# A change to a kernel

A Trainium2 kernel in raw Bass. Each change is traced through the code before it is run; then its result is given, and at the end why.

## The inputs

From the reference program:

~~~python
D_MODEL = 1024
BATCH = 1
SEQ = 256
DEPTH = 1
RET_HEADS = 4
RET_QK_DIM = 128
RET_V_DIM = 256
RET_CHUNK = 128
RET_QK_W = RET_HEADS * RET_QK_DIM
RET_V_W = RET_HEADS * RET_V_DIM
NA_HEADS = 8
NA_HEAD_DIM = 64
NA_W = NA_HEADS * NA_HEAD_DIM
GRID_W = 64
NA_WIN_ROWS = 8
NA_WIN_COLS = 16
NA_Q_BLOCK_COLS = 16
NA_K_BLOCK_COLS = 32
NA_REL_ROWS = 2 * NA_WIN_ROWS - 1
NA_REL_COLS = 2 * NA_WIN_COLS - 1
D_FF = 2816
RMS_EPS = 1e-6
ROPE_BASE = 10000.0
NEG_INF = -1e30
MIX_SPLITS = (RET_QK_W, RET_QK_W, RET_V_W, RET_V_W, NA_W, NA_W, NA_W, D_MODEL, D_MODEL)
MIX_IN_W = sum(MIX_SPLITS)
DEPTH_2 = 2
N_MIXERS = 2
N_A = (DEPTH_2 + 1) // 2
N_B = DEPTH_2 // 2
WIDTH = 3 * D_MODEL // 2
LRU_HEADS = 12
LRU_BLOCK = WIDTH // LRU_HEADS
CONV_A = 4
CONV_B = 3
LRU_C = 8.0
NORM_EPS = 1e-6
_drawn_inputs = setup_inputs
def setup_inputs(seed=0):
    out = dict(first_inputs(seed))
    for name, value in second_inputs(seed + 1).items():
        if name != "x":
            out[name + "_2"] = value
    return out
def setup_inputs(seed=0):
    import zlib
    import numpy as np
    out = dict(_drawn_inputs(seed))
    spreads = {}
    factors = {'na_rel_bias': 8.0,
     'ffn2_post_norm': 3.031,
     'norm_g_2': 3.491,
     'a_conv_b_2': 3.123,
     'a_gate_b_2': 8.0,
     'final_g_2': 2.836}
    for name, (base, spread) in spreads.items():
        noise = np.random.default_rng([zlib.crc32(name.encode()), seed]).standard_normal(out[name].shape)
        drawn = base * np.exp(spread * noise) if base else spread * noise
        out[name] = __import__('jax').numpy.asarray(drawn.astype(out[name].dtype))
    for name, factor in factors.items():
        out[name] = (out[name] * factor).astype(out[name].dtype)
    return out
~~~

## The kernel

This version passes the check below. Parts that the changes do not touch are left out, as marked.

~~~python
from contextlib import ExitStack
import numpy as np
import concourse.bass as bass
from concourse import mybir
F32 = mybir.dt.float32
F32R = mybir.dt.float32r
ALU = mybir.AluOpType
ACT = mybir.ActivationFunctionType
P = 128
S = 256
T = S // P
DM = 1024
KD = DM // P
# ... lines 14 to 29 left out
UNIT = 512
GROUP = 4 * UNIT
RING = 6
# ... lines 33 to 35 left out
FIRST_GROUP = {name: sum(n for _, n in STAGES[:i]) for i, (name, _) in enumerate(STAGES)}
GROUPS = dict(STAGES)
ACC_READERS = {"f1_in": "V" * 2, "f1_out": "V", "mix_in": "AVVVVVVVVAAAA", "na_out": "V", "mix_out": "V",
               "f2_in": "V" * 2, "f2_out": "V", "a_in": "AA", "a_out": "V", "b_in": "V" * 2, "b_out": "V"}
ACC_ORDER = "".join(ACC_READERS.values())
FIRST_ACC = {}
for _name in ACC_READERS:
    FIRST_ACC[_name] = sum(len(v) for k, v in ACC_READERS.items() if k in FIRST_ACC)
FILL_COUNTS = [("f1_in", 2), ("t1", 4), ("rq", 2), ("rk", 2), ("rs", 4), ("rp", 4),
               ("yret", 4), ("merged", 4), ("t2", 4), ("f2_in", 2), ("t3", 4),
               ("a_in", 4), ("t4", 4), ("b_in", 12)]
FIRST_FILL = {name: sum(n for _, n in FILL_COUNTS[:i]) for i, (name, _) in enumerate(FILL_COUNTS)}
SPLIT_COUNTS = [("f1_in", 2), ("t1", 4), ("yret", 4), ("merged", 4), ("t2", 4),
                ("f2_in", 2), ("t3", 4), ("gate", 6), ("t4", 4), ("b_in", 12)]
FIRST_SPLIT = {name: sum(n for _, n in SPLIT_COUNTS[:i]) for i, (name, _) in enumerate(SPLIT_COUNTS)}
WARM = 4
STRAIGHT, CHUNKS = 4, 18
CHUNKS_BEFORE = {"f1_in": 0, "f2_in": CHUNKS}
A_STRAIGHT, A_PAIRS = 4, 8
B_STRAIGHT, B_PAIRS = 4, 20
RELEASE = []
for _name, _n in STAGES:
    for _g in range(_n):
        if _name in CHUNKS_BEFORE and _g >= STRAIGHT:
            RELEASE.append(("chunk", CHUNKS_BEFORE[_name] + _g - STRAIGHT + 1))
        elif _name == "a_in" and _g >= A_STRAIGHT:
            RELEASE.append(("pair", _g - A_STRAIGHT + 1))
        elif _name == "b_in" and _g >= B_STRAIGHT:
            RELEASE.append(("b_half", 2 * (_g - B_STRAIGHT + 1)))
        elif _name == "mix_in" and _g in (4, 6):
            RELEASE.append(("acc0", FIRST_ACC[_name] + _g // 2 + 1))
        elif _name.endswith("_in") and _g % 2 or _name.endswith("_out") and _g == _n - 1:
            if _name == "ret_out":
                RELEASE.append(("ret", T))
            else:
                RELEASE.append(("acc", FIRST_ACC[_name] + (_g // 2 if _name.endswith("_in") else 0) + 1))
        else:
            RELEASE.append(("used", 1 + sum(kind == "used" for kind, _ in RELEASE)))
NORMS = [(0, False, 0.0, None), (1, True, 0.5, "f1_out"), (2, True, 1.0, "mix_out"), (3, True, 0.5, "f2_out"),
         (4, False, 1.0, "a_out"), (5, False, 1.0, "b_out")]
NEXT_GROUP = [FIRST_GROUP[name] for name in ("f1_in", "mix_in", "f2_in", "a_in", "b_in")] + [NG]
class Chain:
    def __init__(self, engine, semaphore):
        self.engine, self.semaphore, self.base, self.n = engine, semaphore, 0, 0
    def __call__(self, instruction):
# ... lines 81 to 87 stand in the diff
        cursor = [base]
        def at(name, shape, dt, offset):
            return nc.alloc_sbuf_tensor_at(name, shape, dt, offset=offset)
        def sb(name, shape, dt=F32):
            size = 4 * int(np.prod(shape[1:]))
            size += -size % 32
            tensor = at(name, shape, dt, cursor[0])
            cursor[0] += size
            return tensor
        def sem(name):
            return ctx.enter_context(nc.semaphore(name))
        w_lo = at("w_lo", [P, RING, GROUP], F32R, cursor[0])
        raw = sb("raw", [P, RING, GROUP])
        w_hi = sb("w_hi", [P, RING, GROUP], F32R)
        xT = sb("xT", [P, KD, 2, S], F32R)
        xT_hi, xT_lo = xT[:, :, 0], xT[:, :, 1]
        x = sb("x", [P, T, DM])
        gains_at = cursor[0]
# ... lines 106 to 112 stand in the diff
        conv_ab = sb("conv_ab", [P, CH])
        conv_b = sb("conv_b", [P, CH, 3])
        gate_b = sb("gate_b", [P, CH, 2])
        logit = sb("logit", [P, 2 * RH + CH])
        ls = [sb(f"ls{i}", [P, 2 * RH + CH]) for i in range(5)]
        lrate = sb("lrate", [P, CH])
        lrate_half = sb("lrate_half", [P, CH])
        eps1 = sb("eps1", [P, 1])
        eps4 = sb("eps4", [P, 1])
        zero = sb("zero", [P, 1])
        spare = sb("spare", [P, 1])
        sumsq = sb("sumsq", [P, 4])
        std = sb("std", [P, 4])
        rstd = sb("rstd", [P, 4])
        rstd0 = sb("rstd0", [P, T])
        half_sums = sb("half_sums", [P, 2])
        half_bias = sb("half_bias", [P, 1])
        ret_sumsq = sb("ret_sumsq", [P, T, RH])
        ret_std = sb("ret_std", [P, T, RH])
        ret_rstd = sb("ret_rstd", [P, T, RH])
        neg_max = sb("neg_max", [P, UNITS])
        prob_sum = sb("prob_sum", [P, UNITS])
        prob_rec = sb("prob_rec", [P, UNITS])
        area = cursor[0] + (base - cursor[0]) % 1024
# ... lines 137 to 145 stand in the diff
        prod = at("prod", [P, 2, T, 256], F32, area + 47104)
        gate_c = at("gate_c", [P, 2, S], F32, area + 51200)
        prod_c = at("prod_c", [P, 2, S], F32, area + 53248)
        warm = at("warm", [P, P + 256], F32, area + 63488)
        rstd0_diag = at("rstd0_diag", [P, T, P], F32, area + 65536)
        rstd0_row = at("rstd0_row", [P, S], F32, area + 66560)
        nqT = at("nqT", [P, UNITS, P], F32, area)
        nkT = at("nkT", [P, NH // 2, S], F32, area + 8192)
        nv = at("nv", [P, T, NH * ND], F32, area + 12288)
        yretT_hi = at("yretT_hi", [P, KD, S], F32R, area)
        yretT_lo = at("yretT_lo", [P, KD, S], F32R, area + 24576)
        rqT = at("rqT", [P, RH, S], F32, area + 16384)
        rkT = at("rkT", [P, RH, S], F32, area + 20480)
        m_ret = at("m_ret", [P, T, DM], F32, area + 16384)
        rv_hi = at("rv_hi", [P, T, RH * RV], F32R, area + 24576)
        rv_lo = at("rv_lo", [P, T, RH * RV], F32R, gains_at)
        ynaT_hi = at("ynaT_hi", [P, NH // 2, S], F32R, area + 12288)
        ynaT_lo = at("ynaT_lo", [P, NH // 2, S], F32R, temp_at + 4096)
        decay = at("decay", [P, RH, T, S], F32, area + 32768)
        decay_lo = at("decay_lo", [P, RH, T, S], F32R, area + 32768)
        decay_hi = [at(f"decay_hi{h}", [P, T, S], F32R, place)
                    for h, place in enumerate((area + 53248, area + 55296, area, area + 2048))]
        m_na = at("m_na", [P, T, DM], F32, area + 32768)
        nqk_part = at("nqk_part", [P, T, 2, S], F32, area + 40960)
        y_ret = at("y_ret", [P, T, RH * RV], F32, area + 40960)
        nv_b = [at(f"nv_b{b}", [P, NH * ND], F32, place)
                for b, place in enumerate((area + 49152, area + 51200, area + 64512, temp_at + 2048))]
        stage = at("stage", [P, T, 512], F32, area + 53248)
        rot_b = at("rot_b", [P, T, 512], F32, area + 57344)
        dist = at("dist", [P, 2, T, S], F32, temp_at + 4096)
        bias_raw = at("bias_raw", [P, 2, GR, KB], F32, area + 61440)
        bias_m = at("bias_m", [P, 2, GR, KB], F32, area + 62464)
        neg_s = at("neg_s", [P, 2, P], F32, area + 63488)
        prob = at("prob", [P, 2, P], F32, temp_at)
        probT = at("probT", [P, 2, P], F32, temp_at + 1024)
        u = at("u", [P, CH, S], F32, area)
        ri = at("ri", [P, CH, 2, S], F32, area + 12288)
        av = at("av", [P, CH, S], F32, area + 36864)
        gate_w = at("gate_w", [P, CH, 2, P], F32, area + 51200)
        a_stage = [at("a_stage0", [P, T, 512], F32, area + 63488), at("a_stage1", [P, T, 512], F32, temp_at)]
        yg_0 = at("yg_0", [P, 4, 512], F32, temp_at)
        yg_4 = at("yg_4", [P, 2, 512], F32, area + 63488)
        yg = [yg_0[:, n] for n in range(4)] + [yg_4[:, n] for n in range(2)]
        yT_hi = at("yT_hi", [P, CH, S], F32R, area + 51200)
        yT_lo = at("yT_lo", [P, CH, S], F32R, area + 12288)
        x_scaled = at("x_scaled", [P, 2, DM // 2], F32, area + 24576)
        squares = at("squares", [P, 2, DM // 2], F32, area + 28672)
        b_gate = at("b_gate", [P, T, 256], F32, area)
        b_prod = at("b_prod", [P, 2, T, 256], F32, area + 2048)
        b_conv = at("b_conv", [P, S], F32, area + 6144)
        b_parts = at("b_parts", [P, 2, 2, S], F32, area + 32768)
        b_y = at("b_y", [P, 2, S], F32, area + 7168)
        acc = ctx.enter_context(nc.psum_tensor("acc", [P, T, 2, UNIT], F32))
        aux = ctx.enter_context(nc.psum_tensor("aux", [P, 4, UNIT], F32))
        landed = [sem(f"landed{i}") for i in range(RING)]
        warm_set = sem("warm_set")
        rstd0_ready = sem("rstd0_ready")
        rstd0_diag_ready = sem("rstd0_diag_ready")
        rstd0_row_full = sem("rstd0_row_full")
        rstd0_row_ready = sem("rstd0_row_ready")
        half_hi, half_lo = sem("half_hi"), sem("half_lo")
        hi_done = sem("hi_done")
        lo_done = sem("lo_done")
        group_used = sem("group_used")
        acc_full = [sem(f"acc_full{t}") for t in range(T)]
        acc_free_act = [sem(f"acc_free_act{t}") for t in range(T)]
        acc_free_dve = [sem(f"acc_free_dve{t}") for t in range(T)]
        gate_ready = [sem(f"gate_ready{t}") for t in range(T)]
        gate_chunk_full = sem("gate_chunk_full")
        chunk_full = sem("chunk_full")
        gate_part = sem("gate_part")
        up_part = sem("up_part")
        gate_summed = sem("gate_summed")
        up_summed = sem("up_summed")
        silu_ready = sem("silu_ready")
        prod_ready = sem("prod_ready")
        chunk_hi = sem("chunk_hi")
        chunk_lo = sem("chunk_lo")
        bank_full = sem("bank_full")
        bank_hi = sem("bank_hi")
        bank_free = sem("bank_free")
        consts_in = sem("consts_in")
        x_landed = [sem(f"x_landed{t}") for t in range(T)]
        turned_landed = [sem(f"turned_landed{j}") for j in range(KD // 2)]
        unit_landed = [sem(f"unit_landed{j}") for j in range(2)]
        unit_hi, unit_lo = sem("unit_hi"), sem("unit_lo")
        first_hi, turned_hi = sem("first_hi"), sem("turned_hi")
# ... lines 233 to 239 stand in the diff
        sqrt_loaded = sem("sqrt_loaded")
        x_ready = sem("x_ready")
        xn_ready = sem("xn_ready")
        act_step = sem("act_step")
        dve_step = sem("dve_step")
        pool_step = sem("pool_step")
        eps_set = sem("eps_set")
        ls_neg = sem("ls_neg")
        ls_exp = sem("ls_exp")
        decay_arg = sem("decay_arg")
        decay_done = sem("decay_done")
        rv_hi_done = sem("rv_hi_done")
        decay_hi_done, decay_lo_done = sem("decay_hi_done"), sem("decay_lo_done")
        dist_in_s = sem("dist_in_s")
        bias_in_s = [sem(f"bias_in{i}") for i in range(2)]
        bias_ready = sem("bias_ready")
        pad_set = sem("pad_set")
        rot_done = sem("rot_done")
        s_full = sem("s_full")
        s_reduced = sem("s_reduced")
        p_ready = sem("p_ready")
        pT_full = sem("pT_full")
        pT_copied = sem("pT_copied")
        p_scaled = sem("p_scaled")
        nv_spread = sem("nv_spread")
        nqk_copied = sem("nqk_copied")
        o_full = sem("o_full")
        y_hi = sem("y_hi")
        y_taken = sem("y_taken")
        ret_sq = sem("ret_sq")
        ret_std_s = sem("ret_std_s")
        y_ret_ready = sem("y_ret_ready")
        ret_acc_full = sem("ret_acc_full")
        merged_ready = sem("merged_ready")
        gate_w_in_s = sem("gate_w_in_s")
        conv_head = sem("conv_head")
        g_full = sem("g_full")
        g_taken = sem("g_taken")
        iu_ready = sem("iu_ready")
        et_ready = sem("et_ready")
        pair_full = sem("pair_full")
        pair_taken = sem("pair_taken")
        gate_tanh_ready = sem("gate_tanh_ready")
        q_ready = sem("q_ready")
        y_low = sem("y_low")
        mult_ready = sem("mult_ready")
        yg_ready = sem("yg_ready")
        b_half_full = sem("b_half_full")
        b_part_copied = sem("b_part_copied")
        b_gate_summed = sem("b_gate_summed")
        b_gate_silu = sem("b_gate_silu")
        b_summed = sem("b_summed")
        b_y_ready = sem("b_y_ready")
        half_full = sem("half_full")
        x_half_ready = sem("x_half_ready")
        x_scaled_ready = sem("x_scaled_ready")
        half_summed = sem("half_summed")
        half_bias_ready = sem("half_bias_ready")
        last_rstd = sem("last_rstd")
        last_out_act = sem("last_out_act")
        last_out_dve = sem("last_out_dve")
        stored = sem("stored")
        def wait_acc_free(pe, t, n):
            a = ACC_ORDER[:n].count("A")
            v = n - a
            if a:
                pe.wait_ge(acc_free_act[t], a)
            if v:
                pe.wait_ge(acc_free_dve[t], v)
        def act_frees(t, instruction):
            instruction.then_inc(acc_free_act[t], 1)
        def pair_bank(b):
            return acc[:, b % 4 // 2, b % 2]
        block = ctx.enter_context(nc.Block())
# ... lines 314 to 320 stand in the diff
                for b in range(NB):
                    for r in range(GR):
# ... lines 323 to 331 stand in the diff
            for j in range(2, KD // 2):
                load_turned(j)
            for g in range(1, 3):
                for half, done in enumerate((part_landed[g - 1], landed[g])):
                    part = slice(half * GROUP // 2, (half + 1) * GROUP // 2)
                    sp.dma_start(raw[:, g, part], weights[g - 1][:, part]).then_inc(done, 16)
            sp.dma_start(raw[:, 3, :], weights[2]).then_inc(landed[3], 16)
            for t in range(T):
                sp.dma_start(x[:, t], x_in[t * P:(t + 1) * P, :]).then_inc(x_landed[t], 16)
            for g in range(4, RING):
                sp.dma_start(raw[:, g, :], weights[g - 1]).then_inc(landed[g], 16)
            for g in range(RING, NG):
                kind, n = RELEASE[g - RING]
                sp.wait_ge({"used": group_used, "acc": acc_full[1], "acc0": acc_full[0], "ret": ret_acc_full, "pair": pair_full, "b_half": b_half_full,
                            "chunk": chunk_full}[kind], n)
                sp.dma_start(raw[:, g % RING, :], weights[g - 1]).then_inc(landed[g % RING], 16)
                if g - RING == FIRST_GROUP["mix_in"] + 1:
                    spread_nv()
            for h in range(2):
                sp.wait_ge(xn_ready, 2 * 2 * 5 + h + 1)
                part = slice(h * DM // 2, (h + 1) * DM // 2)
                sp.dma_start(out[0:P, part], tmp[:, 0, part]).then_inc(stored, 16)
            sp.wait_ge(last_out_dve, 1)
            sp.dma_start(out[P:2 * P, DM // 2:], tmp[:, 1, DM // 2:]).then_inc(stored, 16)
            sp.wait_ge(stored, 16 * 2 * T)
        @block.gpsimd
        def _(pool):
            g = nc.gpsimd
            step = Chain(pool, pool_step)
            g.memset(ident[:], 1.0).then_inc(ones_set, 1)
            pool.wait_ge(ones_set, 1)
            g.affine_select(ident[:], ident[:], pattern=[[1, P]], base=0, channel_multiplier=-1,
                            compare_op=ALU.is_equal, fill=0.0).then_inc(ident_ready, 1)
            g.memset(eps1[:], EPS).then_inc(eps_set, 1)
            g.memset(eps4[:], 4 * EPS).then_inc(eps_set, 1)
            g.memset(zero[:], 0.0).then_inc(eps_set, 1)
            def load_gains(n, post, pre):
                if post is not None:
                    pool.dma_start(gain_post[:], gains[post:post + 1, :].partition_broadcast(P)).then_inc(gains_in, 16)
                pool.dma_start(gain_pre[:], gains[pre:pre + 1, :].partition_broadcast(P)).then_inc(gains_in, 16)
            pool.wait_ge(landed[3], 16)
            for dst, src in ((colmask, colmask_in), (conv_a, conv_a_in), (conv_ab, conv_ab_in),
                             (conv_b, conv_b_in), (gate_b, gate_b_in), (rot, rot_in)):
                pool.dma_start(dst[:], src).then_inc(consts_in, 16)
            pool.dma_start(logit[:, 0:2 * RH], decay_in.partition_broadcast(P)).then_inc(consts_in, 16)
            pool.dma_start(logit[:, 2 * RH:], lam_in).then_inc(consts_in, 16)
            pool.wait_ge(landed[5], 16)
            load_gains(1, 1, 2)
            def load_bias(s):
                if s >= 2:
                    pool.wait_ge(bias_ready, s - 1)
                pool.dma_start(bias_raw[:, s % 2], bias_in[s]).then_inc(bias_in_s[s % 2], 16)
# ... lines 384 to 386 left out
            pool.dma_start(dist[:], dist_in).then_inc(dist_in_s, 16)
# ... lines 388 to 416 left out
            pool.dma_start(gate_w[:], gate_w_in).then_inc(gate_w_in_s, 16)
# ... lines 418 to 428 left out
        def _(act):
# ... lines 430 to 432 left out
            def round_group(g):
                act.wait_ge(landed[g % RING], 16 * (g // RING + 1))
                a.activation(w_hi[:, g % RING], raw[:, g % RING], ACT.Copy).then_inc(hi_done, 1)
# ... lines 436 to 458 left out
                    else:
                        act.wait_ge(acc_free_dve[t], ACC_ORDER[:FIRST_ACC[stage_name] + 1].count("V"))
                    root(t, 1)
                def parts(t):
                    if n == 5:
                        return
                    for h in range(2):
                        take_hi(f"t{n}", 2 * t + h, xT_hi[:, 4 * h:4 * h + 4, t * P:(t + 1) * P], 2 * t + h,
                                source=aux[:, 2 * t + h].rearrange("p (c q) -> p c q", c=4))
                after = NEXT_GROUP[n]
                round_to(after + 2)
                first(0)
                second(0)
                round_to(after + 3)
                parts(0)
                first(1)
                round_to(after + 4)
                second(1)
                parts(1)
            def load_sqrt():
                a.activation(spare[:], zero[:], ACT.Sqrt).then_inc(sqrt_loaded, 1)
                loads[0] += 1
                act.wait_ge(sqrt_loaded, loads[0])
            loads = [0]
            def opening():
                def token_sums(t):
                    act.wait_ge(x_landed[t], 16)
                    step(a.activation(prod[:].rearrange("p a t n -> p (a t n)"), x[:, t], ACT.Square,
                                      accum_out=sumsq[:, 2 + t:3 + t]))
                    a.activation(std[:, 2 + t:3 + t], sumsq[:, 2 + t:3 + t], ACT.Sqrt, bias=eps1[:], scale=1.0 / DM)\
                        .then_inc(pre_std, 1)
                def x_hi(j):
                    act.wait_ge(turned_landed[j], 16)
                    for e in range(2):
                        k = 2 * j + e
                        a.activation(xT_hi[:, k, :], x_turned[:, j, e], ACT.Identity, scale=gain0[:, k:k + 1])\
                            .then_inc(turned_hi, 1)
                def round_unit(j):
                    act.wait_ge(unit_landed[j], 16)
                    part = slice(j * UNIT, (j + 1) * UNIT)
                    a.activation(w_hi[:, 0, part], raw[:, 0, part], ACT.Copy).then_inc(unit_hi, 1)
                def round_half(g, half):
                    part = slice(half * GROUP // 2, (half + 1) * GROUP // 2)
                    act.wait_ge(part_landed[g - 1] if g and half == 0 else landed[g], 16)
                    a.activation(w_hi[:, g, part], raw[:, g, part], ACT.Copy)\
# ... lines 504 to 510 stand in the diff
                x_hi(3)
                round_half(1, 0)
                round_half(1, 1)
                round_half(2, 0)
                round_half(2, 1)
                split[0] = 3
# ... lines 517 to 523 stand in the diff
            def swiglu(which, normed):
                st = f"{which}_in"
                g0, c0, f0 = FIRST_GROUP[st], FIRST_ACC[st], FIRST_FILL[st]
                prods0 = ACC_ORDER[:c0].count("V")
                def silu(j, par, t):
                    act.wait_ge(acc_full[t], c0 + 1 + j)
                    if not (isinstance(j, int) and j == 0 and prods0 == 0):
                        act.wait_ge(acc_free_dve[t], prods0 + j)
                    if prods0 == 0:
                        if isinstance(j, int) and j == 0:
                            act.wait_ge(rstd0_ready, T)
                        a.activation(silu_g[:, t], acc[:, t, par, 0:256], ACT.Silu, scale=rstd0[:, t:t + 1])\
                            .then_inc(gate_ready[t], 1)
                    else:
                        a.activation(silu_g[:, t], acc[:, t, par, 0:256], ACT.Silu).then_inc(gate_ready[t], 1)
                def hidden_hi(j, par):
                    act.wait_ge(bank_full, f0 + 1 + j)
                    dst = hT_hi[:, bass.ds(2 * j, 2), :] if not isinstance(j, int) else hT_hi[:, 2 * j:2 * j + 2, :]
                    a.activation(dst, aux[:, par].rearrange("p (c q) -> p c q", c=2), ACT.Copy).then_inc(bank_hi, 1)
                c_before = CHUNKS_BEFORE[st]
                def gate_second_part(n):
                    act.wait_ge(gate_chunk_full, c_before + n + 1)
                    if n >= 2:
                        act.wait_ge(chunk_lo, c_before + n - 1)
                    a.activation(gate_c[:, n % 2], acc[:, n % 2, 0, S:2 * S], ACT.Copy).then_inc(gate_part, 1)
                def up_second_part(n):
                    act.wait_ge(chunk_full, c_before + n + 1)
                    a.activation(prod_c[:, n % 2], acc[:, n % 2, 1, S:2 * S], ACT.Copy).then_inc(up_part, 1)
                def chunk_silu(n):
                    act.wait_ge(gate_summed, c_before + n + 1)
                    a.activation(gate_c[:, n % 2], gate_c[:, n % 2], ACT.Silu).then_inc(silu_ready, 1)
                def chunk_round(n):
                    act.wait_ge(prod_ready, c_before + n + 1)
                    a.activation(hT_hi[:, STRAIGHT + n, :], prod_c[:, n % 2], ACT.Copy).then_inc(chunk_hi, 1)
                if g0 == 0:
                    silu(0, 0, 0)
                    round_to(g0 + 5)
                    silu(0, 0, 1)
                    silu(1, 1, 0)
                else:
                    silu(0, 0, 0)
                    silu(1, 1, 0)
                    round_to(g0 + 5)
                    silu(0, 0, 1)
                round_to(g0 + 6)
# ... lines 569 to 824 left out
        def _(dve):
# ... lines 826 to 828 left out
            def low_group(g, slot):
                dve.wait_ge(hi_done, g + 1)
                v.tensor_tensor(w_lo[:, slot], raw[:, slot], w_hi[:, slot].bitcast(F32), ALU.subtract)\
# ... lines 832 to 836 left out
            def low_half(g, half):
                assert split[0] == g
# ... lines 839 to 843 left out
                i = v.tensor_tensor(w_lo[:, slot, part], raw[:, slot, part], w_hi[:, slot, part].bitcast(F32),
# ... lines 845 to 863 left out
                        dve.wait_ge(gains_in, (32, 64, 96, 112, 128)[n - 1])
                    if post:
                        dve.wait_ge(post_std, 2 * posts[n] + t + 1)
                        step(v.reciprocal(rstd[:, t:t + 1], std[:, t:t + 1]))
                        if n == 1:
                            step(v.tensor_tensor(rstd[:, t:t + 1], rstd[:, t:t + 1], rstd0[:, t:t + 1], ALU.mult))
                        i = v.scalar_tensor_tensor(tmp[:, t], acc[:, t].rearrange("p h n -> p (h n)"),
                                                   rstd[:, t:t + 1], gain_post[:], ALU.mult, ALU.mult)
                        i.then_inc(acc_free_dve[t], 1)
                        dve.wait_ge(acc_free_dve[t], ACC_ORDER[:FIRST_ACC[stage_name] + 1].count("V"))
                        v.scalar_tensor_tensor(x[:, t], tmp[:, t], factor, x[:, t], ALU.mult, ALU.add)\
                            .then_inc(x_ready, 1)
                    else:
                        dve.wait_ge(acc_full[t], FIRST_ACC[stage_name] + 1)
                        v.tensor_tensor(x[:, t], acc[:, t].rearrange("p h n -> p (h n)"), x[:, t], ALU.add)\
                            .then_inc(acc_free_dve[t], 1)
                    if t == 1:
                        low_to(after + 4)
                    dve.wait_ge(pre_std, 2 * n + t + 1)
                    step(v.reciprocal(rstd[:, 2 + t:3 + t], std[:, 2 + t:3 + t]))
                    for h in range(2):
                        part = slice(h * 512, (h + 1) * 512)
                        v.scalar_tensor_tensor(tmp[:, t, part], x[:, t, part], rstd[:, 2 + t:3 + t],
                                               gain_pre[:, part], ALU.mult, ALU.mult).then_inc(xn_ready, 1)
                    if n < 5:
                        for h in range(2):
                            cols = slice(t * P, (t + 1) * P)
                            take_lo(f"t{n}", 2 * t + h, xT_lo[:, 4 * h:4 * h + 4, cols],
                                    xT_hi[:, 4 * h:4 * h + 4, cols],
                                    aux[:, 2 * t + h].rearrange("p (c q) -> p c q", c=4))
                    if t == 0:
                        low_to(after + 3)
            def opening():
                def x_lo(j):
                    for e in range(2):
                        k = 2 * j + e
                        if j == 0:
                            dve.wait_ge(first_hi, 1)
                        else:
                            dve.wait_ge(turned_hi, k - 1)
                        i = v.scalar_tensor_tensor(xT_lo[:, k, :], x_turned[:, j, e], gain0[:, k:k + 1],
                                                   xT_hi[:, k, :].bitcast(F32), ALU.mult, ALU.subtract)
                    i.then_inc(xn_ready, 1)
                def low_unit(j):
                    dve.wait_ge(unit_hi, j + 1)
# ... lines 909 to 915 stand in the diff
                x_lo(0)
                low_unit(0)
                low_unit(1)
                x_lo(1)
                low_half(0, 1)
                x_lo(2)
                x_lo(3)
                low_half(1, 0)
                low_half(1, 1)
                low_half(2, 0)
                low_half(2, 1)
                low_to(4)
                for t in range(T):
                    dve.wait_ge(pre_std, t + 1)
                    v.reciprocal(rstd0[:, t:t + 1], std[:, 2 + t:3 + t]).then_inc(rstd0_ready, 1)
                dve.wait_ge(rstd0_ready, T)
                for t in range(T):
                    if t == 0:
                        dve.wait_ge(ident_ready, 1)
                    v.tensor_scalar(rstd0_diag[:, t], ident[:], rstd0[:, t:t + 1], None, ALU.mult)\
                        .then_inc(rstd0_diag_ready, 1)
            v.memset(warm[:], 1.0).then_inc(warm_set, 1)
            opening()
            log_gamma = ls[1]
            def rates():
                dve.wait_ge(consts_in, 16 * 8)
                step(v.tensor_scalar(ls[2][:], logit[:], -1.0, None, ALU.mult))
                v.tensor_tensor(ls[0][:], logit[:], ls[2][:], ALU.min).then_inc(ls_neg, 1)
                dve.wait_ge(ls_exp, 1)
                step(v.tensor_scalar(ls[2][:], ls[1][:], 2.0, None, ALU.add))
                step(v.reciprocal(ls[3][:], ls[2][:]))
                step(v.tensor_tensor(ls[2][:], ls[1][:], ls[3][:], ALU.mult))
                step(v.tensor_tensor(ls[3][:], ls[2][:], ls[2][:], ALU.mult))
                step(v.tensor_scalar(ls[4][:], ls[3][:], 1.0 / 17, None, ALU.mult))
                for k in (15, 13, 11, 9, 7, 5, 3):
                    step(v.scalar_tensor_tensor(ls[4][:], ls[4][:], 1.0 / k, ls[3][:], ALU.add, ALU.mult))
                step(v.scalar_tensor_tensor(ls[4][:], ls[4][:], 1.0, ls[2][:], ALU.add, ALU.mult))
                step(v.tensor_scalar(ls[0][:], logit[:], 0.0, None, ALU.min))
                step(v.scalar_tensor_tensor(ls[1][:], ls[4][:], -2.0, ls[0][:], ALU.mult, ALU.add))
                step(v.tensor_scalar(lrate[:], log_gamma[:, 2 * RH:], 8.0, None, ALU.mult))
                step(v.tensor_scalar(lrate_half[:], log_gamma[:, 2 * RH:], 4.0, None, ALU.mult))
                step(v.tensor_scalar(gate_b[:, :, 1], gate_b[:, :, 1], 0.5, None, ALU.mult))
            def swiglu(which):
                st = f"{which}_in"
                g0, f0, q0 = FIRST_GROUP[st], FIRST_FILL[st], FIRST_SPLIT[st]
# ... lines 961 to 1234 left out
            def both_parts(g):
                assert split[0] == g
                dve.wait_ge(landed[g % RING], 16 * (g // RING + 1))
                v.tensor_copy(w_hi[:, g % RING], raw[:, g % RING]).then_inc(hi_done, 1)
# ... lines 1239 to 1392 left out
        def _(pe):
            m = nc.tensor
            def product(dst, hi, lo, k, t, slot, unit, first, last):
                cols = slice(t * P, (t + 1) * P)
                w = slice(unit * UNIT, (unit + 1) * UNIT)
# ... lines 1398 to 1403 left out
            def opening():
                def products(xT, w, g, t, units):
                    column, half = divmod(g, 2)
                    for unit in units:
                        k = 4 * half + unit
                        i = m.matmul(acc[:, t, column], xT[:, k, t * P:(t + 1) * P], w[:, g, unit * UNIT:(unit + 1) * UNIT],
                                     start=k == 0 and xT is xT_hi and w is w_hi,
                                     stop=k == KD - 1 and w is w_lo)
# ... lines 1412 to 1541 left out
            def swiglu(which, n):
# ... lines 1543 to 1557 left out
                def chunk(c):
# ... lines 1559 to 1564 left out
                    for half in range(2):
                        dst = acc[:, c % 2, half]
                        for k in range(KD):
# ... lines 1568 to 1570 left out
                            i = m.matmul(dst[:, 0:S], w_lo[:, slot, w], xT[:, k, 0], start=False, stop=k == KD - 1)
# ... lines 1572 to 1595 left out
            def pair_group(c, t):
                g = g0 + 2 * c + t
                pe.wait_ge(lo_done, g + 1)
                for half in range(2):
                    dst = acc[:, t, half]
                    for k in range(KD):
# ... lines 1602 to 1604 left out
                        i = m.matmul(dst[:, 0:S], w_lo[:, g % RING, w], xT[:, k, 0], start=False, stop=k == KD - 1)
# ... lines 1606 to 1701 left out
            for t in range(T):
                for n in range(4):
                    out_tile("ret_out", n, t, yretT_hi, yretT_lo, KD, aux_target, lambda t: (ret_acc_full, 1))
                    if t == 1 and n == 1:
                        merged_transposes(0)
            for t in range(T):
                wait_acc_free(pe, t, FIRST_ACC["mix_out"])
                for n in range(4):
                    pe.wait_ge(bank_free, FIRST_FILL["merged"] + 2 * t + n // 2 + 1)
                    out_tile("mix_out", n, t, xT_hi, xT_lo, KD, acc_target, lambda t: (acc_full[t], 1),
# ... lines 1712 to 1740 left out
            def pair_product(b, half):
# ... lines 1742 to 1749 left out
                for k in range(KD):
# ... lines 1751 to 1753 left out
                    i = m.matmul(dst, w_lo[:, slot, w], xT_hi[:, k, :], start=False, stop=k == KD - 1)
# ... lines 1755 to 1783 left out
            def b_pair(n):
# ... lines 1785 to 1790 left out
                for half in range(2):
                    dst = acc[:, n % 2, half]
                    for k in range(KD):
# ... lines 1794 to 1796 left out
                        i = m.matmul(dst[:, 0:S], w_lo[:, g % RING, w], xT[:, k, 0], start=False, stop=k == KD - 1)
# ... lines 1798 to 1806 left out
def _stream(inputs):
    def columns(w, order):
        w = w.reshape(KD, P, -1)[:, :, order]
        w = w.reshape(2, 4, P, order.shape[0], UNIT).transpose(3, 0, 2, 1, 4)
        return w.reshape(-1, P, GROUP)
    def pairs(w, order):
        w = w.reshape(KD, P, -1)[:, :, order]
        return w.transpose(2, 1, 0, 3).reshape(-1, P, GROUP)
    def rows(w):
        return w.reshape(-1, 2, P, DM).transpose(0, 2, 1, 3).reshape(-1, P, GROUP)
    def blocks(parts, width, at):
        each = at[1] // width
        return np.array([[p * at[1] + b * width + i for p in parts for i in range(width)] for b in range(each)])
    ff = blocks((0, 1), 256, (0, FF))[:STRAIGHT // 2]
    ff_chunks = blocks((0, 1), P, (0, FF))[STRAIGHT:]
    mix_starts = {"rq": 0, "rk": 512, "rv": 1024, "rg": 2048, "nq": 3072, "nk": 3584, "nv": 4096,
                  "gr": 4608, "gn": 5632}
    mix = np.array([np.arange(mix_starts[n] + 512 * c, mix_starts[n] + 512 * (c + 1))
                    for n, c in (("nv", 0), ("rq", 0), ("rk", 0), ("rv", 0), ("rv", 1),
                                 ("rg", 0), ("rg", 1), ("gr", 0), ("gr", 1), ("gn", 0), ("gn", 1))])
    nqk = np.arange(mix_starts["nq"], mix_starts["nv"]).reshape(4, 2 * P)
    a_cols = np.array([np.arange(W2 + 512 * c, W2 + 512 * (c + 1)) for c in range(2)])
    a_pairs = np.concatenate([np.arange(W2 + 1024, 2 * W2), np.arange(W2)]).reshape(A_PAIRS, 2 * P)
    b_cols = blocks((0, 1, 3, 2), P, (0, W2))[:B_STRAIGHT // 2]
    b_pairs = np.stack([blocks(parts, P, (0, W2)) for parts in ((1, 2), (3, 0))], axis=1)[B_STRAIGHT // 2:]
    b_pairs = b_pairs.reshape(B_PAIRS, 2 * P)
    a = {k: np.asarray(v) for k, v in inputs.items()}
    return np.concatenate([
        columns(a["ffn1_w_in"][0], ff), pairs(a["ffn1_w_in"][0], ff_chunks), rows(a["ffn1_w_out"][0]), columns(a["w_mix_in"][0], mix[:2]),
        pairs(a["w_mix_in"][0], nqk), columns(a["w_mix_in"][0], mix[2:]),
        rows(a["w_na_out"][0]), rows(a["w_ret_out"][0]), rows(a["w_mix_out"][0]),
        columns(a["ffn2_w_in"][0], ff), pairs(a["ffn2_w_in"][0], ff_chunks), rows(a["ffn2_w_out"][0]), columns(a["a_w_in_2"][0], a_cols), pairs(a["a_w_in_2"][0], a_pairs),
        rows(a["a_w_out_2"][0]), columns(a["b_w_in_2"][0], b_cols), pairs(a["b_w_in_2"][0], b_pairs), rows(a["b_w_out_2"][0])])
def _bias_windows(rel):
    rows = rel[:, REL_R // 2 - (GR - 1):REL_R // 2 + GR]
    padded = np.pad(rows, ((0, 0), (0, 0), (GW - 1 - REL_C // 2, GW - 1 - REL_C // 2)))
    p, b, e, r, c, key_r, key_c = np.ix_(range(NH // 2), range(NB), range(2), range(GR), range(QB), range(GR), range(KB))
    windows = padded[2 * p + e, key_r - r + GR - 1, np.array(KEY0)[b] + key_c - (b * QB + c) + GW - 1]
    return windows.reshape(UNITS, P, GR, KB)
def _by_chunk(v):
    v = np.asarray(v)
    return np.moveaxis(v.reshape(v.shape[:-1] + (CH, P)), (-1, -2), (0, 1))
def kernel(**inputs):
    import concourse.bacc as bacc
    from concourse.bass_utils import run_bass_kernel_spmd
    f = np.float32
    inv = (f(1.0) / (f(10000.0) ** np.linspace(0.0, 1.0, 64, dtype=f))).astype(f)
    angle = np.arange(S, dtype=f)[:, None] * inv[None, :]
    rot = np.stack([np.cos(angle), np.sin(angle), -np.sin(angle)], axis=1).astype(f)
    rot = rot.reshape(T, P, 3, 64).transpose(1, 0, 2, 3)
    block = np.array([KINDS.index(i) for i in range(3)])[None, :, None]
    col = block * QB + (np.arange(P) % QB)[:, None, None]
    start = np.clip(col - WIN // 2, 0, GW - WIN)
    key = np.array(KEY0)[block] + np.arange(KB)[None, None, :]
    colmask = np.where((key >= start) & (key < start + WIN), f(0), f(-BIG)).astype(f)
    diff = (np.arange(S)[None, :] - np.arange(S)[:, None]).astype(f)
# ... lines 1863 to 1874 stand in the diff
        "colmask_in": colmask,
        "dist_in": dist,
        "decay_in": np.concatenate([a["ret_decay_fwd"], a["ret_decay_bwd"]], axis=1),
        "lam_in": _by_chunk(a["a_lambda_2"][0]),
        "bias_in": _bias_windows(a["na_rel_bias"][0]),
        "gate_w_in": a["a_gate_w_2"][0].reshape(CH, P, 2, P).transpose(1, 0, 2, 3),
        "gate_b_in": a["a_gate_b_2"][0].reshape(CH, 2, P).transpose(2, 0, 1),
        "conv_a_in": _by_chunk(a["a_conv_w_2"][0]),
        "conv_ab_in": _by_chunk(a["a_conv_b_2"][0]),
        "conv_b_in": _by_chunk(a["b_conv_w_2"][0]),
    }
    nc = bacc.Bacc("TRN2", target_bir_lowering=False, num_devices=1)
    args = {}
    for name, value in arrays.items():
        arrays[name] = np.ascontiguousarray(value)
        args[name] = nc.dram_tensor(name, arrays[name].shape, F32, kind="ExternalInput").ap()
    args["out"] = nc.dram_tensor("out", (S, DM), F32, kind="ExternalOutput").ap()
    build(nc, **args)
    result = run_bass_kernel_spmd(nc, [arrays], core_ids=[0])
    return np.asarray(result.results[0]["out"]).reshape(1, S, DM)
~~~

## The check

Each version is built for the chip and then run in the instruction-level simulator with its race detector on. The run must end, and the outputs must be finite and agree with the reference within bounds. A version can fail by a data race, a semaphore race, a deadlock, NaN or inf, wrong values, a read of memory that it has not written, or a refusal by the build. The simulator fills memory that was never written with NaN and refuses most reads of bytes that still belong to an earlier tile.

## Change 1, to the kernel above

~~~diff
--- before.py
+++ after.py
@@ -81,7 +81,7 @@
         instruction.then_inc(self.semaphore, 1)
         self.n += 1
         self.engine.wait_ge(self.semaphore, self.base + self.n)
-def build(nc, first_in, weights, x_turned_in, x_in, gain0_in, gains, rot_in, colmask_in, dist_in, decay_in, lam_in, bias_in, gate_w_in,
+def build(nc, first_in, weights, x_first_in, x_turned_in, x_in, gains, rot_in, colmask_in, dist_in, decay_in, lam_in, bias_in, gate_w_in,
           gate_b_in, conv_a_in, conv_ab_in, conv_b_in, out):
     with ExitStack() as ctx:
         base = nc.sbuf_base + (-nc.sbuf_base) % 32
@@ -106,7 +106,6 @@
         gain_post = sb("gain_post", [P, DM])
         gain_pre = sb("gain_pre", [P, DM])
         ident = sb("ident", [P, P])
-        gain0 = sb("gain0", [P, KD])
         rot = sb("rot", [P, T, 3, 64])
         colmask = sb("colmask", [P, 3, KB])
         conv_a = sb("conv_a", [P, CH, 4])
@@ -137,9 +136,11 @@
         temp_at = nc.sbuf_usable_end - 4 * T * DM - 64
         temp_at = temp_at() if callable(temp_at) else temp_at
         temp_at -= temp_at % 32
-        assert temp_at - area >= 67584, temp_at - area
+        assert temp_at - 4 * KD - area >= 67584, temp_at - area
         tmp = at("tmp", [P, T, DM], F32, temp_at)
         x_turned = at("x_turned", [P, KD // 2, 2, S], F32, temp_at)
+        x_first = at("x_first", [P, KD + 2 * S], F32, temp_at - 4 * KD)
+        gain0 = x_first[:, 0:KD]
         hT_hi = at("hT_hi", [P, FF // P, S], F32R, area)
         hT_lo = at("hT_lo", [P, FF // P, S], F32R, area + 22528)
         silu_g = at("silu_g", [P, T, 256], F32, area + 45056)
@@ -233,7 +234,6 @@
         part_landed = [sem(f"part_landed{g}") for g in range(1, 3)]
         ones_set = sem("ones_set")
         ident_ready = sem("ident_ready")
-        gain0_landed = sem("gain0_landed")
         gains_in = sem("gains_in")
         post_std = sem("post_std")
         pre_std = sem("pre_std")
@@ -314,7 +314,7 @@
         @block.sync
         def _(sp):
             def load_turned(j):
-                sp.dma_start(x_turned[:, j].rearrange("p k q -> p (k q)"), x_turned_in[j]).then_inc(turned_landed[j], 16)
+                sp.dma_start(x_turned[:, j].rearrange("p k q -> p (k q)"), x_turned_in[j - 1]).then_inc(turned_landed[j], 16)
             def spread_nv():
                 for t in range(T):
                     sp.wait_ge(acc_free_act[t], ACC_ORDER[:FIRST_ACC["mix_in"] + 1].count("A"))
@@ -323,9 +323,8 @@
                         first = r % 2 * GW + KEY0[b]
                         sp.dma_start(nv_b[b][r * KB:(r + 1) * KB, :], nv[first:first + KB, r // 2, :])\
                             .then_inc(nv_spread, 16)
-            load_turned(0)
-            for j in range(2):
-                sp.dma_start(raw[:, 0, j * UNIT:(j + 1) * UNIT], first_in[j]).then_inc(unit_landed[j], 16)
+            sp.dma_start(x_first[:], x_first_in).then_inc(turned_landed[0], 16)
+            sp.dma_start(raw[:, 0, UNIT:2 * UNIT], first_in[1]).then_inc(unit_landed[1], 16)
             load_turned(1)
             sp.dma_start(raw[:, 0, 2 * UNIT:].rearrange("p (j n) -> p j n", j=2),
                          first_in[2:4].rearrange("j p n -> p j n")).then_inc(landed[0], 16)
@@ -504,7 +503,7 @@
                         .then_inc(hi_done if half else half_hi, 1)
                 round_unit(0)
                 round_unit(1)
-                act.wait_ge(gain0_landed, 16)
+                act.wait_ge(turned_landed[0], 16)
                 x_hi(1)
                 round_half(0, 1)
                 x_hi(2)
@@ -517,7 +516,7 @@
                 round_to(4)
                 for t in range(T):
                     token_sums(t)
-            act.dma_start(gain0[:], gain0_in).then_inc(gain0_landed, 16)
+            act.dma_start(raw[:, 0, 0:UNIT], first_in[0]).then_inc(unit_landed[0], 16)
             act.wait_ge(eps_set, 3)
             load_sqrt()
             opening()
@@ -909,7 +908,6 @@
                     part = slice(j * UNIT, (j + 1) * UNIT)
                     v.tensor_tensor(w_lo[:, 0, part], raw[:, 0, part], w_hi[:, 0, part].bitcast(F32), ALU.subtract)\
                         .then_inc(unit_lo, 1)
-                dve.wait_ge(gain0_landed, 16)
                 dve.wait_ge(turned_landed[0], 16)
                 v.tensor_tensor(xT_hi[:, 0:2, :], x_turned[:, 0], gain0[:, 0:2].unsqueeze(2).to_broadcast([P, 2, S]),
                                 ALU.mult).then_inc(first_hi, 1)
@@ -1863,12 +1861,13 @@
     dist = np.stack([np.maximum(diff, 0), np.maximum(-diff, 0)]).reshape(2, T, P, S).transpose(2, 0, 1, 3)
     a = {k: np.asarray(v) for k, v in inputs.items()}
     stream = _stream(inputs)
+    x_turned = a["x"][0].T.reshape(KD // 2, 2, P, S).transpose(0, 2, 1, 3).reshape(KD // 2, P, 2 * S)
     arrays = {
         "first_in": stream[0].reshape(P, 4, UNIT).transpose(1, 0, 2),
         "weights": stream[1:],
-        "x_turned_in": a["x"][0].T.reshape(KD // 2, 2, P, S).transpose(0, 2, 1, 3).reshape(KD // 2, P, 2 * S),
+        "x_first_in": np.concatenate([a["ffn1_pre_norm"].reshape(KD, P).T, x_turned[0]], axis=1),
+        "x_turned_in": x_turned[1:],
         "x_in": a["x"][0],
-        "gain0_in": a["ffn1_pre_norm"].reshape(KD, P).T,
         "gains": np.concatenate([a["ffn1_pre_norm"], a["ffn1_post_norm"], a["mix_pre_norm"], a["mix_post_norm"],
                                  a["ffn2_pre_norm"], a["ffn2_post_norm"], a["norm_g_2"], a["final_g_2"][None]]),
         "rot_in": rot,
~~~

### Trace

1. The diff, hunk by hunk.
- Hunk 1: `build` gains `x_first_in` and loses `gain0_in`.
- Hunk 2: `sb("gain0", [P, KD])` is removed, so later `sb` tensors move down 32 bytes.
- Hunk 3: the assert subtracts `4 * KD`. New tensor `x_first`, `[P, KD + 2 * S]`, at `temp_at - 4 * KD`; `gain0 = x_first[:, 0:KD]`.
- Hunk 4: semaphore `gain0_landed` is removed.
- Hunk 5: `load_turned(j)` reads `x_turned_in[j - 1]`.
- Hunk 6: SP loads `x_first[:]` on `turned_landed[0]` in place of `load_turned(0)`, and loads only unit 1 of `raw[:, 0]`.
- Hunk 7: ACT waits on `turned_landed[0]` in place of `gain0_landed`.
- Hunk 8: ACT's DMA loads unit 0 of `raw[:, 0]` on `unit_landed[0]`.
- Hunk 9: DVE's wait on `gain0_landed` goes.
- Hunk 10: host arrays `x_first_in` and `x_turned_in = x_turned[1:]`.

2. Bytes of `x_first`. KD = 8, S = 256, so 520 fp32 = 2080 bytes per partition, at [temp_at − 32, temp_at + 2048). Columns 0:8 lie at [temp_at − 32, temp_at). Columns 8:520 lie at [temp_at, temp_at + 2048). `x_turned` is `[P, 4, 2, 256]` at `temp_at`, so `x_turned[:, 0]` is 512 fp32 at [temp_at, temp_at + 2048), exactly those columns. `x_turned[:, 1]` starts at temp_at + 2048, so the DMA does not reach it. `temp_at` is a multiple of 32, so the new start is too.

3. Host data. `ffn1_pre_norm.reshape(KD, P).T` is [128, 8] and `x_turned[0]` is [128, 512]. Concatenated on axis 1 they give [128, 520], the shape of `x_first`, gains first. Both sides are F32, so the SP DMA needs no cast. The keys of `arrays` match the new signature, and `build(nc, **args)` binds by name.

4. Indices of `load_turned`. `x_turned_in` now has 3 entries. `load_turned(1)` reads entry 0 = old chunk 1. The loop `range(2, KD // 2)` gives j = 2, 3, reading entries 1 and 2 = old chunks 2 and 3. j = 0 is no longer called, so index −1 never occurs. Each chunk lands where it did.

5. Does the assert hold? `temp_at` comes from `nc.sbuf_usable_end` and `area` from `nc.sbuf_base`, neither printed, so the sum cannot be formed. `area` is `cursor[0]` rounded up to `base` plus a multiple of 1024, so removing 32 bytes leaves it unchanged or lowers it by 1024. The assert fails only if the old slack was under 32 bytes and `area` stays put; the printed lines do not settle this.

6. Does anything overwrite `gain0` in [temp_at − 32, temp_at)? Highest printed ends above `area`:
- `rstd0_row`: 66560 + 1024 = 67584.
- `a_stage0` and `yg_4`: 63488 + 4096 = 67584.
- `rstd0_diag`: 65536 + 1024 = 66560.
- `nv_b[2]`: 64512 + 2048 = 66560.
All end at or below area + 67584, which the new assert places at or below temp_at − 32. Tensors placed at `temp_at` start above the range. Only the `x_first` DMA writes those 32 bytes.

7. Semaphores. `turned_landed[0]` gets one DMA, +16, and is waited at 16 by ACT and DVE. `unit_landed[0]` gets one DMA, now from ACT; `unit_landed[1]` gets one from SP. The Trainium skill, "DMA: Bandwidth & Descriptors", states that only the full 16 means all data has landed, and warns against two in-flight DMAs on one semaphore. Each of these has a single DMA and a wait at 16, so no other increment can meet the wait. All four uses of `gain0_landed` (declaration, increment, two waits) are removed together.

8. Readers of `gain0`.
- ACT: `x_hi(1)`, `x_hi(2)` and `x_hi(3)` use `scale=gain0[:, k:k + 1]` for k = 2..7, all after `act.wait_ge(turned_landed[0], 16)`.
- DVE: the `tensor_tensor` into `xT_hi[:, 0:2, :]` follows `dve.wait_ge(turned_landed[0], 16)`, and every `x_lo(j)` comes later on the same queue.
The removed DVE wait is covered by the wait that remains. `gain0` is now an access pattern with row pitch 520; `gain0[:, k:k + 1]` is still a [128, 1] fp32 SBUF operand starting at partition 0, legal as an ACT scale and a DVE pointer scalar.

9. Unit 0 of `raw`. The ACT DMA is the first ACT instruction and waits on nothing. A plain F32 copy from the ACT queue is a legal HWDGE transfer. `round_unit(0)` waits on `unit_landed[0]` ≥ 16 before reading `raw[:, 0, 0:512]`. DVE's `low_unit(0)` waits on `unit_hi` ≥ 1, which follows that. The three writers of slot 0 cover columns 0:512, 512:1024 and 1024:2048, which are disjoint. The slot is refilled at g = 6 only after `RELEASE[0]`, unchanged. No cycle of waits is added.

10. Who writes `x_turned[:, 0]` under that name before its first read? Before the change, `load_turned(0)` wrote it as `x_turned`. After the change the only writes under the name `x_turned` are chunks 1, 2 and 3. Bytes [temp_at, temp_at + 2048) are written solely by `sp.dma_start(x_first[:], x_first_in)`, under the separately allocated tensor `x_first`. The reads were not renamed:
- `v.tensor_tensor(xT_hi[:, 0:2, :], x_turned[:, 0], gain0[:, 0:2]...)` reads them as `x_turned`.
- `x_lo(0)` reads `x_turned[:, 0, e]` for e = 0, 1.
The order is sound (step 7) and the values are right (steps 2 and 3), but the bytes were last written as `x_first`. The check refuses most reads of bytes that still belong to another tile.

11. Does the printed code already read across names? `w_lo` and `raw` share an address, but `w_lo` is written under its own name by `v.tensor_tensor(w_lo[...], raw[...], ...)` before PE reads it. `tmp` shares `temp_at` and is written as `tmp[:, t]` before it is read. In the printed lines each alias is written under its name first, and `x_turned[:, 0]` is now the exception. No printed line rewrites chunk 0 as `x_turned`, so the suspicion stays open and leads to a refused read.

12. Later reuse of [temp_at, temp_at + 2048). `tmp[:, 0]` is first written by ACT in norm 1, after the waits in `opening` that follow the `x_first` landing. The DMA adds no race there.

13. Weighing. Indices, shapes, semaphore counts and ordering close in steps 2 to 9 and 12. The assert of step 5 is possible but needs a slack under 32 bytes and is not shown by the printed lines. The cross-name read of step 10 occurs on every schedule, at the first DVE instruction of `opening`, right after `dve.wait_ge(turned_landed[0], 16)`. If the simulator tracked only raw addresses for tensors from `alloc_sbuf_tensor_at`, the version would give correct results. The forecast is that the read of `x_turned[:, 0]`, whose bytes belong to `x_first`, is refused.

Verdict before the run: it reads memory that it has not written, or goes out of bounds (chance of passing: 35 in 100).

### Result

The version read memory that it had not written, or went out of bounds.

~~~text
RuntimeError: Attempt to read data for sbuf tensor x_turned_88 (id: 45) accessed memory that's potentially conflicting with
  - x_first_89 (line 90, 
~~~

## Trying a fix

Step 10 found this fault: `x_turned_88` (id 45) is the reader and `x_first_89` the conflicting tensor. Its "line 90" is the allocation in `at`; the message is cut there. The first load, gains and chunks need one owner, so `x_turned` becomes a view of `x_first`.

~~~diff
--- before.py
+++ after.py
@@ -139,6 +139,6 @@
         assert temp_at - 4 * KD - area >= 67584, temp_at - area
         tmp = at("tmp", [P, T, DM], F32, temp_at)
-        x_turned = at("x_turned", [P, KD // 2, 2, S], F32, temp_at)
-        x_first = at("x_first", [P, KD + 2 * S], F32, temp_at - 4 * KD)
+        x_first = at("x_first", [P, KD + KD * S], F32, temp_at - 4 * KD)
+        x_turned = x_first[:, KD:].rearrange("p (j k q) -> p j k q", j=KD // 2, k=2)
         gain0 = x_first[:, 0:KD]
         hT_hi = at("hT_hi", [P, FF // P, S], F32R, area)
@@ -324,5 +324,5 @@
                         sp.dma_start(nv_b[b][r * KB:(r + 1) * KB, :], nv[first:first + KB, r // 2, :])\
                             .then_inc(nv_spread, 16)
-            sp.dma_start(x_first[:], x_first_in).then_inc(turned_landed[0], 16)
+            sp.dma_start(x_first[:, 0:KD + 2 * S], x_first_in).then_inc(turned_landed[0], 16)
             sp.dma_start(raw[:, 0, UNIT:2 * UNIT], first_in[1]).then_inc(unit_landed[1], 16)
             load_turned(1)
~~~

All four loads and every printed read of `gain0` and `x_turned` now go through `x_first`, at unchanged addresses and under unchanged waits. It takes 8224 bytes from `temp_at - 32`, ending where `tmp` ends, and the space assert already held in the failed run. The remaining risks are the four-way rearrange of a slice, an unprinted use of `x_turned` and a fault hidden behind the first; all look small. Chance of passing: 90 in 100.

The patched version passed the check.

The run confirms that one allocation with `x_turned` as its view passes; not run on a chip. Both hunks were tested together, so neither is proven alone. Addresses, data and waits stay as they were, so the program does the same as before and the patch only quiets the check. It gives up nothing of the change, and the printed code shows no other place to mend. The doubt about an unprinted use of `x_turned` did not come true.

## Why change 1 failed

The deciding rule comes from the check and the message: the simulator refuses most reads under one tensor of bytes that still belong to another. Before the change, `load_turned(0)` wrote the chunk as `x_turned`, the name under which it was read.

By the code only the checker objects (not run on a chip). The read follows a wait for the full 16 on a semaphore with one DMA, which the Trainium skill, "DMA: Bandwidth & Descriptors", states means all data has landed.

The trace in hindsight. Step 10 decided it, and its byte ranges from step 2 recount correctly.

Step 5 could not form the space sum. The result settles it, since the run got past the assert and the patched version keeps it unchanged. The doubt in step 13, that the simulator might track raw addresses for `alloc_sbuf_tensor_at` tensors, is settled: the message names both tensors.

Step 11 spoke for the printed lines only. Step 12 (first write of `tmp[:, 0]`) rested partly on left-out lines, as did the release of slot 0 in step 9. The patched version shares that code and passed.

To carry over. When a change moves a write from one to another of several overlapping tensors placed with `alloc_sbuf_tensor_at`, check that every read of the written bytes, until they are written again, uses the tensor that was written, or a view of it. The simulator refuses most reads of them under a second, overlapping allocation even when addresses and waits are right.
